# A change to a kernel

A Trainium2 kernel in raw Bass. Each change is traced through the code before it is run; then its result is given, and at the end why.

## The inputs

From the reference program:

~~~python
D_MODEL = 1024
BATCH = 1
SEQ = 512
DEPTH = 2
N_HEADS_A = 8
HEAD_DIM_A = 64
WIDTH_A = N_HEADS_A * HEAD_DIM_A
DILATED_PATTERNS = ((128, 1), (512, 4), (2048, 16))
N_POOL_GROUPS = 4
POOL_WINDOWS = (2, 4, 8, 16)
WIDTH_B = D_MODEL // 2
POOL_GROUP_DIM = WIDTH_B // N_POOL_GROUPS
MIX_WIDTH_EVEN = WIDTH_A + WIDTH_B
IN_WIDTH_EVEN = 3 * WIDTH_A + WIDTH_B
REL_BUCKETS = 32
REL_MAX_DISTANCE = 2048
N_HEADS_C = 4
INNER_C = 2 * D_MODEL
HEAD_DIM_C = INNER_C // N_HEADS_C
CONV_WIDTH = 4
QKV_BLOCK = 4
MLSTM_CHUNK = 64
D_FF = 256 * ((8 * D_MODEL // 3 + 255) // 256)
FFN_RESIDUAL = 0.5
RMS_EPS = 1e-6
N_EVEN = (DEPTH + 1) // 2
N_ODD = DEPTH // 2
kernel_name = 'hybrid_dilated_pool_mlstm_macaron'
~~~

The reference program's inputs, by name, type and shape:

~~~text
x: float32 [1, 512, 1024]
rel_bias: float32 [32, 8]
norm_gains: float32 [2, 3, 1024]
ffn_w_gate: float32 [2, 2, 1024, 2816]
ffn_w_up: float32 [2, 2, 1024, 2816]
ffn_w_down: float32 [2, 2, 2816, 1024]
ev_w_in: float32 [1, 1024, 2048]
ev_q_gain: float32 [1, 64]
ev_k_gain: float32 [1, 64]
ev_pool_w: float32 [1, 4, 128, 128]
ev_pool_scale: float32 [1, 512]
ev_w_out: float32 [1, 1024, 1024]
od_w_in: float32 [1, 1024, 4096]
od_conv_w: float32 [1, 4, 2048]
od_conv_b: float32 [1, 2048]
od_wq: float32 [1, 512, 4, 4]
od_wk: float32 [1, 512, 4, 4]
od_wv: float32 [1, 512, 4, 4]
od_w_gates: float32 [1, 6144, 8]
od_b_gates: float32 [1, 8]
od_skip: float32 [1, 2048]
od_out_gain: float32 [1, 2048]
od_w_out: float32 [1, 2048, 1024]
~~~

## The kernel

This version passes the check below. Parts that the changes do not touch are left out, as marked.

~~~python
import math
from contextlib import ExitStack
import numpy as np
import concourse.bass as bass
from concourse import mybir
F32 = mybir.dt.float32
F32R = mybir.dt.float32r
ACT = mybir.ActivationFunctionType
ALU = mybir.AluOpType
P = 128
T = 512
DM = 1024
KX = DM // P
NFFN = 4
FF = 2816
FT = FF // P
SLOTS = 4
KMAX = 8
EPS = 1e-6
HA, EA = 8, 64
# ... lines 21 to 29 left out
CT = INNER // P
HT_ = CT // HC
# ... lines 32 to 38 left out
PLAIN = (5, 4, 3, 3)
# ... lines 40 to 44 left out
TH_ = T // 2
GATE_UNIT = 8
WARM = 12
SPREAD = (4, 0, 5, 1, 6, 2, 7, 3)
C_NORM, C_CONV, C_CONVB, C_SKIP, C_GAIN, C_PSC, C_QG, C_KG, C_BG = 0, 48, 112, 128, 144, 160, 164, 165, 166
NPAR = 167
K_ID, K_ONE, K_HS, K_MASK, K_FIX, K_SEL, K_ROW = 0, 128, 256, 384, 416, 480, 516
# ... lines 52 to 108 left out
def trunk(nc, xT, par_d, cst_d, hot_d, relb_d, w3_d, wgr_d, poolw_d, pick_d, gu_d, down_d, down2_d, ein_d, eout_d,
          oin_d, oout_d, skew_d, out_d):
    ctx = ExitStack()
    with ctx:
        def sb(name, shape, dt=F32):
            return ctx.enter_context(nc.sbuf_tensor(name, shape, dt))
        def sem(name):
            return ctx.enter_context(nc.semaphore(name))
# ... lines 117 to 120 left out
        CST = sb("CST", [P, NCST])
        W3 = sb("W3", [P, 5, CT, 4])
        WP = sb("WP", [P, 2 * CT, 2 * HC])
# ... lines 124 to 129 left out
        def region(name, nbytes):
            base = nc.sbuf_base
            sb(name, [P, nbytes // 4])
            return base
        TB = T * 4
# ... lines 135 to 141 stand in the diff
        SB = KMAX * P * 4
        RING = at("RING", [P, 2 * SLOTS * KMAX * P], ring0, 0)
        RAW = [RING[:, 2 * s * KMAX * P:(2 * s + 1) * KMAX * P] for s in range(SLOTS)]
# ... lines 145 to 152 stand in the diff
        HOT = at("HOT", [P, BW], hr0, 6 * TB)
        HOTR = at("HOTR", [P, BW], hr0, 6 * TB, F32R)
        RELB = at("RELB", [P, HA], hr0, 15 * TB // 2)
        QK = at("QK", [P, 8, T], e0, 0)
        SQB = at("SQB", [P, 8, T], e0, 8 * TB)
        V = SQB
        G = at("G", [P, HA, T], e0, 16 * TB)
        U = at("U", [P, NG, PAD + T], e0, 24 * TB)
        WSUM = at("WSUM", [P, 2, PAD + T], e0, 24 * TB + NG * (PAD + T) * 4)
        POOLW = at("POOLW", [P, NG, P], e0, 31 * TB)
        ROWH = at("ROWH", [P, T], tmp0, 5 * TB, F32R)
        ROWL = at("ROWL", [P, T], tmp0, 6 * TB, F32R)
        PICK = at("PICK", [P, 8 * P], e0, 32 * TB)
        PICKR = at("PICKR", [P, 8 * P], e0, 32 * TB, F32R)
        WGR = at("WGR", [P, 3, CT, 4, 2 * HC], e0, 29 * TB)
        XM = at("XM", [P, CT, T], e0, 0)
        XC = at("XC", [P, CT, T], e0, CT * TB)
        MEM = at("MEM", [P, 2, T], e0, 2 * CT * TB, F32R)
        BD0 = at("BD0", [P, 3, HT_, P], tmp0, 5 * TB)
        YH = at("YH", [P, CT, T], e0, 0, F32R)
        YL = at("YL", [P, CT, T], e0, CT * TB, F32R)
        SZ = at("SZ", [P, CT, T], hr0, 0)
        Q = at("Q", [P, HT_, T], xr0, 0)
        AM = at("AM", [P, HT_, P], xr0, 4 * TB)
        AM0 = at("AM0", [P, HT_, P], tmp0, 2 * TB)
        PO = [0] + [sum(T - P * i for i in range(j)) for j in range(1, TT + 1)]
        PTL = at("PTL", [P, PO[TT]], xr0, 5 * TB, F32R)
        PTH = at("PTH", [P, PO[TT]], xr0, 8 * TB, F32R)
        VH = at("VH", [P, CT, T], e0, 0, F32R)
        VL = at("VL", [P, HT_, T], ring0, 6 * SB, F32R)
        BD = at("BD", [P, 3, HT_, P], xr0, 12 * TB)
        SQX = at("SQX", [P, T], xr0, 15 * TB)
# ... lines 185 to 197 stand in the diff
        PAIR = [RING[:, 4 * b * KMAX * P:4 * (b + 1) * KMAX * P] for b in range(2)]
        SQH = at("SQH", [P, T], tmp0, 2 * TB, F32R)
        SQL = at("SQL", [P, T], tmp0, 3 * TB, F32R)
# ... lines 201 to 206 left out
        PS = [BANKS[:, b, :] for b in range(8)]
        AUX = PS[4]
        x_in = [sem(f"x_in{m}") for m in range(KX)]
        half_in = [sem(f"half_in{j}") for j in range(2)]
        warm_ready, start_hi, start_lo = sem("warm_ready"), sem("start_hi"), sem("start_lo")
        par_in, cst_in, hot_in, skew_out, skew_in, prep_in, out_done = (
            sem(n) for n in ("par_in", "cst_in", "hot_in", "skew_out", "skew_in", "prep_in", "out_done"))
        weights_in = [sem(f"weights_in{s}") for s in range(SLOTS)]
        hi_ready, lo_ready, unit_done = sem("hi_ready"), sem("lo_ready"), sem("unit_done")
        bank_free = sem("bank_free")
        silu_ready, sr_ready, hh_ready, hl_ready = (sem(n) for n in ("silu_ready", "sr_ready", "hh_ready", "hl_ready"))
        xh_ready, xl_ready, sqt_ready, sq_ready = (sem(n) for n in ("xh_ready", "xl_ready", "sqt_ready", "sq_ready"))
        sq_hi, sq_lo = sem("sq_hi"), sem("sq_lo")
        norm_sum, std_ready, rstd_ready = sem("norm_sum"), sem("std_ready"), sem("rstd_ready")
        small_ready = sem("small_ready")
        bias_ready, bias_sum, bias_staged = sem("bias_ready"), sem("bias_sum"), sem("bias_staged")
        row_hi, row_lo, pick_ready, half_done, half_free = (
            sem(n) for n in ("row_hi", "row_lo", "pick_ready", "half_done", "half_free"))
        mem_clear = sem("mem_clear")
        qk_sq, qk_rows, row_std, row_rstd, qk_bcast, qk_normed = (
            sem(n) for n in ("qk_sq", "qk_rows", "row_std", "row_rstd", "qk_bcast", "qk_normed"))
        v_turned, v_ready = sem("v_turned"), sem("v_ready")
        s_done, s_shift, p_exp, p_inv, p_ready, pt_done, pt_ready, pv_done = (
            sem(n) for n in ("s_done", "s_shift", "p_exp", "p_inv", "p_ready", "pt_done", "pt_ready", "pv_done"))
        attn_hi, attn_lo, diff_ready, pool_mm, pool_hi, pool_lo = (
            sem(n) for n in ("attn_hi", "attn_lo", "diff_ready", "pool_mm", "pool_hi", "pool_lo"))
        tap0, conv_step, xc_ready, sz_ready, prep_ready = (
            sem(n) for n in ("tap0", "conv_step", "xc_ready", "sz_ready", "prep_ready"))
        gate_sum, gate_rows, fg_rows, fg_abs, log_rows = (
            sem(n) for n in ("gate_sum", "gate_rows", "fg_rows", "fg_abs", "log_rows"))
        a_rows, m_rows, mem_hi, mem_lo, sel_ready, a_turned, acol_ready = (
            sem(n) for n in ("a_rows", "m_rows", "mem_hi", "mem_lo", "sel_ready", "a_turned", "acol_ready"))
        bd_ready, item_done = sem("bd_ready"), sem("item_done")
        item_read = [sem(f"item_read{b}") for b in range(3)]
        wt_exp, wt_ready = sem("wt_exp"), sem("wt_ready")
        vh_ready, pth_ready, ptl_ready = sem("vh_ready"), sem("pth_ready"), sem("ptl_ready")
        num_done, den_abs, num_sq, ssq_step, tstd_ready, num_read = (
            sem(n) for n in ("num_done", "den_abs", "num_sq", "ssq_step", "tstd_ready", "num_read"))
        column_sum, factor_ready, den_ready = sem("column_sum"), sem("factor_ready"), sem("den_ready")
# ... lines 246 to 252 stand in the diff
        pair_in, pair_sum = ([sem(f"{n}{b}") for b in range(2)] for n in ("pair_in", "pair_sum"))
        late_in = [sem(f"late_in{s}") for s in range(SLOTS)]
        early_in, early_hi, early_lo, early_done, early_half, early_free = (
            sem(n) for n in ("early_in", "early_hi", "early_lo", "early_done", "early_half", "early_free"))
        vector_step, scalar_step, pool_step = sem("vector_step"), sem("scalar_step"), sem("pool_step")
# ... lines 258 to 271 left out
        SPREAD_BANK = (4, 5, 6, 7, 5, 4, 6, 7)
# ... lines 273 to 280 left out
        def block_banks(p):
            return 2 * (p % 2), 2 * (p % 2) + 1
        def plain_bank(f, n):
            return n + 1 if f < 2 and 4 <= n < 7 else n % 4
        def block_count(f, p):
            return sum(FT - PLAIN[i] for i in range(f)) + p - PLAIN[f]
# ... lines 287 to 293 left out
        def has_early(f, p):
            return p != ALONE[f] and 0 <= early_index(f, p) < EARLY
        def leads(f, p):
            return has_early(f, p) and (p == PLAIN[f] or not has_early(f, p - 1))
        def early_pairs(f):
            return [p for p in range(FT) if has_early(f, p)]
        def early_tiles(f, p):
            c, first = early_index(f, p) // 4, FT - LATE[f] - 12
# ... lines 302 to 312 left out
        NU = 2 * FT
        block = ctx.enter_context(nc.Block())
        @block.sync
        def _(sp):
            def load(q, j, src):
                sp.wait_ge(unit_done, 4 * q + j - 3)
                sp.dma_start(RAW[j][:, 0:src.shape[1]], src).then_inc(weights_in[j], 16)
            def load_half(q, j, src, first):
                sp.wait_ge(unit_done, 4 * q + j - 3)
                sp.dma_start(RAW[j][:].rearrange("p (m c) -> p m c", m=2),
                             src[:, :, first:first + 4 * P].rearrange("m p c -> p m c")).then_inc(weights_in[j], 16)
            def load_pair(f, p):
                b = p % 2
                sp.dma_start(ASR[:, b, 0, :], gu_d[f, 2 * p + 1, :, 0:4 * P]).then_inc(pair_in[b], 16)
                sp.dma_start(ASR[:, b, 1, :], gu_d[f, 2 * p, :, 4 * P:8 * P]).then_inc(pair_in[b], 16)
# ... lines 328 to 334 stand in the diff
                def load_early(p):
                    e = early_count(f, p)
                    if p == PLAIN[f]:
                        sp.wait_ge(unit_done, base + 4)
                    if e:
                        sp.wait_ge(early_done, e)
                    m, tiles = 2 * (early_index(f, p) % 4), early_tiles(f, p)
                    for third in early_pieces(f, p):
                        ks = [k for k in tiles if k // 8 == third]
                        first, n, at_ = ks[0] % 8 * P, len(ks) * P, (ks[0] - tiles[0]) * P
                        sp.dma_start(DRAW[:].rearrange("p (m c) -> p m c", m=2)[:, :, at_:at_ + n],
                                     down_d[f, 8 * third + m:8 * third + m + 2, :, first:first + n]
                                     .rearrange("m p c -> p m c")).then_inc(early_in, 16)
                plain = 2 * PLAIN[f]
# ... lines 349 to 355 stand in the diff
                    if n == plain + 1:
                        load_early(PLAIN[f])
                    elif n % 2 and p == ALONE[f]:
                        load_early(p + 1)
                    elif n % 2 and has_early(f, p) and not leads(f, p):
                        load_early(p)
                for m in range(KX):
                    n, tile = NU + m, PAIRED[m]
                    extra = LATE[f] - 6
                    sp.wait_ge(unit_done, base + n - 3)
                    if extra:
                        sp.dma_start(RAW[n % 4][:, 0:P], down_d[f, 8 + tile, :, 7 * P:8 * P]).then_inc(late_in[n % 4], 16)
                    sp.dma_start(RAW[n % 4][:, extra * P:LATE[f] * P], down2_d[f, tile]).then_inc(weights_in[n % 4], 16)
                if f == 0:
                    sp.wait_ge(early_done, EARLY)
                    for side in range(2):
                        rows = slice(P // 2 * side, P // 2 * side + P // 2)
                        sp.dma_start(RELB[rows, :], relb_d[0:P // 2]).then_inc(hot_in, 16)
                        sp.dma_start(HOT[rows, :], hot_d[0:P // 2]).then_inc(hot_in, 16)
                    sp.dma_start(PICK[:], pick_d).then_inc(prep_in, 16)
                    sp.dma_start(POOLW[:], poolw_d).then_inc(prep_in, 16)
                if f == 2:
                    sp.dma_start(WGR[:].rearrange("p a c o n -> p (a c o n)"), wgr_d).then_inc(prep_in, 16)
# ... lines 379 to 382 left out
            def projection(q0, n, src, after):
                with sp.Fori(1, n) as i:
# ... lines 385 to 446 left out
        def _(pe):
            def unit(q, j, kt, hi, lo, order=None, ready=None, bank=None):
                bank = j if bank is None else bank
# ... lines 450 to 452 left out
            def products(j, bank, order, n0, n1, hi, lo, ready=None):
                for n in range(n0, n1):
# ... lines 455 to 460 left out
                    last = pe.matmul(PS[bank][:], LO[j][:, c], hi(k), start=False, stop=(n == len(order) - 1))
# ... lines 462 to 498 left out
            def norm(r):
                one = SELR[:, HC:HC + 1].to_broadcast([P, P])
# ... lines 501 to 505 left out
            def bias_part(n):
# ... lines 507 to 509 left out
                if n >= 4:
                    pe.wait_ge(bias_staged, n - 3)
                h, (z0, z1) = n // 2, ((0, T), (T, BW))[n % 2]
                pe.matmul(PS[4 + n % 4][:, 0:z1 - z0], RB[:, h:h + 1].to_broadcast([P, P]),
# ... lines 514 to 538 stand in the diff
                    pe.wait_ge(bank_free, n + 2)
# ... lines 540 to 557 stand in the diff
                    e, tiles = early_count(f, p), early_tiles(f, p)
                    pe.wait_ge(early_lo, e + 1)
                    pe.wait_ge(hl_ready, 22 * f + tiles[-1] + 1)
                    if p == PLAIN[f]:
                        pe.wait_ge(bank_free, base + 2 * p + 3)
                    for half in range(2):
                        if e:
                            pe.wait_ge(early_free, 2 * e - 1 + half)
                        for k, h in enumerate(tiles):
                            col = slice((4 * half + k) * P, (4 * half + k) * P + P)
                            bank = PS[6 + half][:]
                            pe.matmul(bank, DHI[:, col], HH[:, h % 8, :], start=(k == 0), stop=False)
                            pe.matmul(bank, DHI[:, col], HL[:, h % 8, :], start=False, stop=False)
                            last = pe.matmul(bank, DLO[:, col], HH[:, h % 8, :], start=False, stop=(h == tiles[-1]))
                        last.then_inc(early_done if half else early_half, 1)
                kt = LATE[f]
                def hh(k):
                    return HH[:, (FT - kt + k) % 8, :]
                def hl(k):
                    return HL[:, (FT - kt + k) % 8, :]
# ... lines 578 to 609 left out
            def even_mixer():
# ... lines 611 to 619 left out
                def square_rows():
                    pe.wait_ge(bias_staged, 2 * HA)
                    for n, m in enumerate((0, 1, 4, 5, 2, 3, 6, 7)):
                        pe.wait_ge(qk_sq, m + 1 if n < 4 else max(m, 5) + 1)
                        group = 32 * (SPREAD.index(m) % 4)
                        last = pe.matmul(PS[5][group:group + 32, :], CST[:, K_HS + 16 * m:K_HS + 16 * m + 32],
                                         SQB[:, m, :], start=(n < 4), stop=(n >= 4))
                    last.then_inc(qk_rows, 1)
                def spread(n, part):
                    m, bank = SPREAD[n], SPREAD_BANK[n]
# ... lines 630 to 671 left out
                def turn_values(m):
# ... lines 673 to 677 left out
                    for j in range(TT):
                        last = pe.transpose(PS[4][:, j * P:j * P + P], SQB[:, 4 + m, j * P:j * P + P], ident)
# ... lines 680 to 688 left out
                def half_product(n, m, bank, k0, k1, first):
                    slot, col = n % SLOTS, m % 2 * 4 * P
                    for k in range(k0, k1):
# ... lines 692 to 694 left out
                        last = pe.matmul(PS[bank][:], LO[slot][:, c], HH[:, first + k, :], start=False, stop=(k == 3))
# ... lines 696 to 726 left out
                def turn(st):
                    _, i = STEPS[st]
                    for half in range(2):
# ... lines 730 to 733 left out
                        for j in range(i + 1):
                            last = pe.transpose(PS[2 + half][:, j * P:j * P + P],
                                                TMP[:, 2 * (st % 2) + half, j * P:j * P + P], ident)
                        last.then_inc(pt_done, 1)
                def values(st):
# ... lines 739 to 748 left out
                    for j in range(i + 1):
                        for half in range(2):
                            head = 2 * hp + half
                            last = pe.matmul(PS[6 + hp % 2][EA * half:EA * half + EA, i * P:i * P + P],
# ... lines 753 to 780 left out
            def odd_mixer():
# ... lines 782 to 784 left out
                def bank(item):
# ... lines 786 to 789 left out
                def joined(h):
                    pe.wait_ge(bd_ready, h + 1)
                    ps = bank((h, "A", 0))
                    for c in range(HT_):
                        last = pe.matmul(ps[:, c * P:c * P + P], (BD if h else BD0)[:, 0, c, :],
                                         (BD if h else BD0)[:, 1, c, :], start=True, stop=True)
                    last.then_inc(item_done, 1)
                for u in range(4, 2 * CT):
                    unit(q0 + u // 4, u % 4, KX, xh, xl)
                    m, z = u - GATE_UNIT, u - CT
                    if 0 <= m < CT and m % 2:
# ... lines 801 to 803 left out
                        for g, (tokens, tile) in enumerate(((XC, m - 1), (XC, m), (XM, m - 1), (XM, m))):
                            last = pe.matmul(AUX[32 * g:32 * g + 2 * HC, :], WP[:, g // 2 * CT + tile, :],
# ... lines 806 to 811 left out
                    if z == 12:
                        pe.wait_ge(a_rows, 1)
                        for j in range(TT):
                            last = pe.transpose(PS[6][:, HC * j:HC * j + HC], TMP[0:HC, 4, j * P:j * P + P],
# ... lines 816 to 829 left out
                def value(h, c):
                    ps = bank((h, "v", c))
                    for j in range(TT):
                        last = pe.matmul(ps[:, j * P:j * P + P], XM[:, HT_ * h + c, j * P:j * P + P],
# ... lines 834 to 842 left out
                def score(h, j):
# ... lines 844 to 846 left out
                    for c in range(HT_):
                        last = pe.matmul(ps[:, 0:T - P * j], XC[:, HT_ * h + c, j * P:j * P + P], Q[:, c, j * P:],
                                         start=(c == 0), stop=(c == HT_ - 1))
                    last.then_inc(item_done, 1)
                for h in range(HC):
# ... lines 852 to 868 left out
                    for j in range(TT):
# ... lines 870 to 872 left out
                        for c in range(HT_):
# ... lines 874 to 878 left out
                            last = pe.matmul(PS[c][:, j * P:], VL[:, c, keys], pth, start=False, stop=end)
# ... lines 880 to 884 left out
                        last = pe.matmul(PS[4][:, j * P:], one, ptl, start=False, stop=end)
# ... lines 886 to 910 left out
        def _(act):
# ... lines 912 to 957 left out
            def block_ffn(f, q0, r, after):
                base = 4 * q0
                def split(n, cols):
                    j = n % SLOTS
                    act.wait_ge(weights_in[j], 16 * ((base + n) // 4 + 1))
                    if LATE[f] == 7 and NU <= n < NU + KX:
                        act.wait_ge(late_in[j], 16 * (2 * (f - 1) + (n - NU) // SLOTS + 1))
                    act.activation(HI[j][:, cols], RAW[j][:, cols], ACT.Copy).then_inc(hi_ready, 1)
                def sums_split(p, i):
                    g = block_count(f, p)
# ... lines 968 to 971 left out
                    act.activation(ASH[:, p % 2, 2 * i:2 * i + 2, :], ASR[:, p % 2, 2 * i:2 * i + 2, :],
                                   ACT.Copy).then_inc(sum_hi, 1)
# ... lines 974 to 976 left out
                def h_high(p):
                    act.wait_ge(bank_free, base + 2 * p + 6)
                    if has_early(f, p) and p - 8 in early_tiles(f, p):
                        act.wait_ge(early_done, early_count(f, p) + 1)
                    act.activation(HH[:, p % 8, :], SG[:, p % 2, :], ACT.Copy).then_inc(hh_ready, 1)
                def early_split(p):
# ... lines 983 to 994 stand in the diff
                    split(4, whole)
                    squares_high(now)
                    form_inputs(f, 0)
# ... lines 998 to 1062 left out
                split(2 * first + 1, right)
                silu(first - 1, 1.0)
                for p in range(first, FT):
                    nxt = p + 1 if p + 1 < FT else None
# ... lines 1067 to 1083 stand in the diff
                        early_split(p)
                    silu(p, -1.0)
                    if has_early(f, p):
                        h_high(p)
                split(NU + 2, late)
                h_high(FT - 1)
# ... lines 1090 to 1099 left out
            def even_mixer():
                act.wait_ge(hot_in, 64)
                act.activation(HOTR[:], HOT[:], ACT.Copy).then_inc(bias_ready, 1)
                act.activation(RB[:], RELB[:], ACT.Copy).then_inc(bias_ready, 1)
                def staged(n):
                    h, (z0, z1) = n // 2, ((0, T), (T, BW))[n % 2]
                    act.wait_ge(bias_sum, n + 1)
                    act.activation(STG[h // 4][:, h % 4, z0:z1], PS[4 + n % 4][:, 0:z1 - z0],
                                   ACT.Copy).then_inc(bias_staged, 1)
# ... lines 1109 to 1341 left out
        def _(dve):
# ... lines 1343 to 1380 left out
            def form(f, a):
                gain, done = C_NORM + 8 * GAIN_OF[f], 4 * f + a
                dve.wait_ge(form_in, done + 1)
                dve.scalar_tensor_tensor(BFR[:, a, 0, :], X[:, a, 0:TH_], par(gain + a), MID[:, 0, :], ALU.mult,
                                         ALU.subtract).then_inc(form_step, 1)
                dve.tensor_tensor(BFR[:, a, 1, :], MID[:, 3, :], MID[:, 0, :], ALU.subtract)
                dve.wait_ge(form_step, 2 * done + 1)
                dve.scalar_tensor_tensor(BFR[:, a, 2, :], BFR[:, a, 0, :], -1.0, MID[:, 3, :], ALU.mult,
                                         ALU.subtract).then_inc(form_step, 1)
                dve.wait_ge(form_step, 2 * done + 2)
                dve.scalar_tensor_tensor(BFR[:, a, 3, :], BFR[:, a, 2, :], -1.0, MID[:, 2, :], ALU.mult,
                                         ALU.subtract).then_inc(form_made, 1)
# ... lines 1393 to 1403 left out
            def block_ffn(f, q0, r, after):
                base = 4 * q0
                def split(n, cols):
                    j = n % SLOTS
                    dve.wait_ge(hi_ready, base + n + 1)
                    dve.tensor_tensor(LO[j][:, cols], RAW[j][:, cols], HI[j][:, cols].bitcast(F32),
                                      ALU.subtract).then_inc(lo_ready, 1)
                def sums_second(p):
# ... lines 1412 to 1414 left out
                    dve.tensor_tensor(ASR[:, b, 2, :], ASR[:, b, 1, :], RAW[2 * b][:, 0:4 * P],
                                      ALU.add).then_inc(sum_made, 1)
                def sums_third(p):
                    b, g = p % 2, block_count(f, p)
                    dve.wait_ge(sum_made, 2 * g + 1)
                    dve.tensor_tensor(ASR[:, b, 3, :], ASR[:, b, 2, :], RAW[2 * b][:, 4 * P:8 * P],
                                      ALU.add).then_inc(sum_made, 1)
                def sums_split(p, i):
                    g = block_count(f, p)
                    dve.wait_ge(sum_hi, 2 * g + 1 + i)
                    dve.tensor_tensor(ASL[:, p % 2, 2 * i:2 * i + 2, :], ASR[:, p % 2, 2 * i:2 * i + 2, :],
                                      ASH[:, p % 2, 2 * i:2 * i + 2, :].bitcast(F32), ALU.subtract).then_inc(sum_lo, 1)
                def gate(p):
                    if p < PLAIN[f]:
                        src = PS[plain_bank(f, 2 * p)]
# ... lines 1430 to 1436 stand in the diff
                    if p < PLAIN[f]:
                        src = PS[plain_bank(f, 2 * p + 1)]
# ... lines 1439 to 1476 stand in the diff
                    dve.tensor_tensor(two_halves(DLO, n), two_halves(DRAW, n), two_halves(DHI, n).bitcast(F32),
                                      ALU.subtract).then_inc(early_lo, 1)
                def early_add(p, half):
                    e, m = early_count(f, p), 2 * (early_index(f, p) % 4) + half
                    dve.wait_ge(early_done if half else early_half, e + 1)
                    dve.scalar_tensor_tensor(X[:, m, :], PS[6 + half][:], 0.5, X[:, m, :], ALU.mult,
                                             ALU.add).then_inc(early_free, 1)
                whole, right = slice(0, KMAX * P), slice(4 * P, KMAX * P)
                now, first, late = GAIN_OF[f], PLAIN[f], slice(0, LATE[f] * P)
                if f == 0:
                    split(4, whole)
                    squares_low(now)
                    form(f, 0)
# ... lines 1490 to 1492 left out
                    form(f, 1)
                    form_split(f, 0)
                    split(6, whole)
                    up(0)
                    form(f, 2)
# ... lines 1498 to 1500 left out
                    up(1)
                    form(f, 3)
# ... lines 1503 to 1512 left out
                elif f == 1:
# ... lines 1514 to 1534 left out
                    up(1)
# ... lines 1536 to 1538 left out
                    up(2)
                else:
                    squares_low(now)
                    form_split(f, 2)
                    form(f, 3)
# ... lines 1544 to 1547 left out
                    up(0)
# ... lines 1549 to 1552 left out
                    up(1)
                dve.wait_ge(sum_made, 2 * block_count(f, first) + 2)
# ... lines 1555 to 1557 left out
                gate(first - 1)
                split(2 * first + 1, right)
                up(first - 1)
                for p in range(first, FT):
# ... lines 1562 to 1585 stand in the diff
                        sums_split(nxt, 1)
                        up(p)
                        early_add(p, 0)
                        split(2 * nxt + 1, right)
                        early_add(p, 1)
                    elif nxt:
                        sums_second(nxt)
# ... lines 1593 to 1602 stand in the diff
                        gate(p)
                        split(2 * nxt + 1, right)
# ... lines 1605 to 1614 stand in the diff
                        split(NU + 2, late)
                        up(p)
                split(NU + 3, late)
                def split_behind(m):
# ... lines 1619 to 1637 left out
            def even_mixer():
# ... lines 1639 to 1644 left out
                def project(n):
                    dve.wait_ge(unit_done, N_EIN + n + 1)
# ... lines 1647 to 1737 left out
            def odd_mixer():
# ... lines 1739 to 1758 left out
                for lq in range(8):
                    for j in range(SLOTS):
# ... lines 1761 to 1770 left out
                        if c == CT + 12:
                            for n in range(2):
                                dve.wait_ge(mem_hi, n + 1)
                                last = dve.tensor_tensor(MEM[32:32 + HC, n, :], TMP[0:HC, 2 + n, :],
# ... lines 1775 to 1921 left out
        def _(pool):
# ... lines 1923 to 1970 left out
            def gate_weights():
                pool.wait_ge(prep_in, 64)
                flat = [CT, 4, 2 * HC]
                for t in range(3):
                    last = pool.tensor_tensor(WGR[:, t], WGR[:, t], W3[:, t].unsqueeze(3).to_broadcast([P] + flat),
# ... lines 1976 to 1983 left out
            def block_diagonals(h):
# ... lines 1985 to 1987 left out
                for t in range(3):
                    w = W3[:, (3, 4, 2)[t], HT_ * h:HT_ * h + HT_, :].unsqueeze(2).to_broadcast([P, HT_, 32, 4])
                    out = (BD if h else BD0)[:, t].rearrange("p c (g o) -> p c g o", g=32)
                    last = pool.tensor_tensor(out, w, mask, ALU.mult)
# ... lines 1992 to 2047 left out
def lay_out(a):
    w = {}
    w["xT"] = a["x"][0].T.reshape(KX, P, T).transpose(1, 0, 2)
    gate, up, down = (a[n].reshape((NFFN,) + a[n].shape[2:]) for n in ("ffn_w_gate", "ffn_w_up", "ffn_w_down"))
# ... lines 2052 to 2091 left out
~~~

## The check

Each version is built for the chip and then run in the instruction-level simulator with its race detector on. The run must end, and the outputs must be finite and agree with the reference within bounds. A version can fail by a data race, a semaphore race, a deadlock, NaN or inf, wrong values, a read of memory that it has not written, or a refusal by the build. The simulator fills memory that was never written with NaN and refuses most reads of bytes that still belong to an earlier tile.

## Change 1, to the kernel above

~~~diff
--- before.py
+++ after.py
@@ -135,7 +135,7 @@
         ring0 = region("ring", 2 * SLOTS * KMAX * P * 4)
         xr0 = region("x_region", 16 * TB)
         hr0 = region("h_region", 16 * TB)
-        e0 = region("mixer_region", 34 * TB)
+        e0 = region("mixer_region", 35 * TB)
         tmp0 = region("tmp_region", 8 * TB)
         def at(name, shape, base, offset, dt=F32):
             return nc.alloc_sbuf_tensor_at(name, shape, dt, offset=base + offset)
@@ -145,8 +145,8 @@
         LO = [at(f"LO{s}", [P, KMAX * P], ring0, 2 * s * SB, F32R) for s in range(SLOTS)]
         HI = [at(f"HI{s}", [P, KMAX * P], ring0, (2 * s + 1) * SB, F32R) for s in range(SLOTS)]
         TMP = at("TMP", [P, 8, T], tmp0, 0)
-        XH = at("XH", [P, KX, T], xr0, 0, F32R)
-        XL = at("XL", [P, KX, T], xr0, 8 * TB, F32R)
+        XHL = at("XHL", [P, 2, KX, T], xr0, 0, F32R)
+        XH, XL = XHL[:, 0], XHL[:, 1]
         HH = at("HH", [P, 8, T], hr0, 0, F32R)
         HL = at("HL", [P, 8, T], hr0, 8 * TB, F32R)
         STG = [at(f"STG{n}", [P, HA // 2, BW], hr0, 8 * n * TB) for n in range(2)]
@@ -185,13 +185,14 @@
         SQY = at("SQY", [P, T], xr0, 21 * TB // 2)
         WT2 = at("WT2", [P, 2 * P], xr0, 15 * TB // 2)
         WT = [TMP[:, 0, :], TMP[:, 1, 0:3 * P], WT2[:], TMP[:, 1, 3 * P:T]]
-        BF = at("BF", [P, 4, 4, TH_], e0, 0, F32R)
-        BFR = at("BFR", [P, 4, 4, TH_], e0, 16 * TB)
-        BFL = at("BFL", [P, 4, 4, TH_], e0, 16 * TB, F32R)
-        ASR = at("ASR", [P, 2, 4, T], e0, 8 * TB)
-        ASL = at("ASL", [P, 2, 4, T], e0, 8 * TB, F32R)
+        BFR = at("BFR", [P, 4, 4, TH_], e0, 8 * TB)
+        BFHL = at("BFHL", [P, 2, 4, 4, TH_], e0, 0, F32R)
+        BF, BFL = BFHL[:, 0], BFHL[:, 1]
+        ASR = at("ASR", [P, 2, 4, T], e0, 16 * TB)
+        ASL = at("ASL", [P, 2, 4, T], e0, 16 * TB, F32R)
         ASH = at("ASH", [P, 2, 4, T], e0, 24 * TB, F32R)
-        MID = at("MID", [P, 4, TH_], e0, 32 * TB)
+        MID = at("MID", [P, 6, TH_], e0, 32 * TB)
+        MIDS = MID[:, 0:4, :].rearrange("p (m n) t -> p m n t", m=2)
         DRAW = at("DRAW", [P, KMAX * P], tmp0, 4 * TB)
         DLO = at("DLO", [P, KMAX * P], tmp0, 4 * TB, F32R)
         DHI = at("DHI", [P, KMAX * P], tmp0, 6 * TB, F32R)
@@ -246,7 +247,9 @@
         y_pre, y_ready, yh_ready, yl_ready = (sem(n) for n in ("y_pre", "y_ready", "yh_ready", "yl_ready"))
         one_done, five_done, six_done, seven_done = (
             sem(n) for n in ("one_done", "five_done", "six_done", "seven_done"))
-        one_copied, mid_made, three_done = (sem(n) for n in ("one_copied", "mid_made", "three_done"))
+        one_copied, five_copied, six_copied, seven_copied, three_done = (
+            sem(n) for n in ("one_copied", "five_copied", "six_copied", "seven_copied", "three_done"))
+        up_added, low_joined, gate_added = sem("up_added"), sem("low_joined"), sem("gate_added")
         form_in, form_step, form_made, form_hi, form_lo = (
             sem(n) for n in ("form_in", "form_step", "form_made", "form_hi", "form_lo"))
         sum_made, sum_hi, sum_lo = sem("sum_made"), sem("sum_hi"), sem("sum_lo")
@@ -328,7 +331,7 @@
             def first_pairs(f):
                 for p in (PLAIN[f], PLAIN[f] + 1):
                     if f == 2:
-                        sp.wait_ge(five_done, block_count(1, FT - 2 + p % 2) + 1)
+                        sp.wait_ge(seven_done, block_count(1, FT - 2 + p % 2) + 1)
                     load_pair(f, p)
             def block_ffn(f, q0, after):
                 base = 4 * q0
@@ -349,7 +352,7 @@
                 for n in range(SLOTS, NU):
                     u = n if n < plain else n ^ 1
                     if n % 2 == 0 and n // 2 >= PLAIN[f] + 2:
-                        sp.wait_ge(five_done, block_count(f, n // 2 - 2) + 1)
+                        sp.wait_ge(seven_done, block_count(f, n // 2 - 2) + 1)
                         load_pair(f, n // 2)
                     load(q0 + n // 4, n % 4, gu_d[f, u])
                     p = n // 2 - 1
@@ -514,25 +517,37 @@
                           HOTR[:, z0:z1], start=True, stop=True).then_inc(bias_sum, 1)
             def block_ffn(f, q0, r):
                 base = 4 * q0
-                def product(out, w_hi, w_lo, tokens):
-                    x_hi, x_lo = tokens
+                def product(out, w_hi, w_lo, tokens, fresh=True, shares=False):
                     for k in range(4):
                         c = slice(k * P, k * P + P)
-                        pe.matmul(out, w_hi[:, c], x_hi(k), start=(k == 0), stop=False)
-                        pe.matmul(out, w_hi[:, c], x_lo(k), start=False, stop=False)
-                        last = pe.matmul(out, w_lo[:, c], x_hi(k), start=False, stop=(k == 3))
+                        both = tokens(k)
+                        pe.matmul(out, w_hi[:, c], both[:, 0, :], start=(fresh and k == 0), stop=False,
+                                  skip_group_check=shares)
+                        pe.matmul(out, w_hi[:, c], both[:, 1, :], start=False, stop=False, skip_group_check=shares)
+                        last = pe.matmul(out, w_lo[:, c], both[:, 0, :], start=False, stop=(k == 3),
+                                         skip_group_check=shares)
+                    return last
+                def chained(bank, w_hi, w_lo, tokens, fresh):
+                    parts = bank.rearrange("p (m t) -> p m t", m=2)
+                    for k in range(4):
+                        c = slice(k * P, k * P + P)
+                        both = tokens(k)
+                        pe.matmul(parts, w_hi[:, c], both, start=(fresh and k == 0), stop=False, skip_group_check=True)
+                        last = pe.matmul(parts[:, 0, :], w_lo[:, c], both[:, 0, :], start=False, stop=(k == 3),
+                                         skip_group_check=True)
                     return last
                 def plain(tile, half):
                     t = slice(TH_ * half, TH_ * half + TH_)
-                    return (lambda k: XH[:, tile + k, t]), (lambda k: XL[:, tile + k, t])
+                    return lambda k: XHL[:, :, tile + k, t]
                 def form(i):
-                    return (lambda k: BF[:, k, i, :]), (lambda k: BFL[:, k, i, :])
+                    return lambda k: BFHL[:, :, k, i, :]
                 def summed(p, i):
                     return ASH[:, p % 2, i, :], ASL[:, p % 2, i, :]
                 def block(p):
                     n, g = base + 2 * p, block_count(f, p)
                     up, gate = 2 * (p % 2), 2 * (p % 2) + 1
                     up_bank, gate_bank = (PS[i] for i in block_banks(p))
+                    chain = PS[4 + p % 2]
                     left, right = slice(0, 4 * P), slice(4 * P, 8 * P)
                     low, high = slice(0, TH_), slice(TH_, T)
                     pe.wait_ge(lo_ready, n + 1)
@@ -540,18 +555,20 @@
                     if p == PLAIN[f]:
                         pe.wait_ge(std_ready, r + 1)
                         pe.wait_ge(form_lo, 4 * f + 4)
-                    if g:
-                        pe.wait_ge(mid_made, 5 * g - 2)
-                    product(PS[5][:, low], HI[up][:, left], LO[up][:, left], plain(0, 0)).then_inc(one_done, 1)
+                    if g >= 2:
+                        pe.wait_ge(low_joined, g if p == PLAIN[f] else g - 1)
+                    chained(chain, HI[up][:, left], LO[up][:, left], plain(0, 0), True).then_inc(one_done, 1)
                     pe.wait_ge(sum_lo, 2 * g + 1)
-                    product(PS[4][:, low], *summed(p, 0), form(1)).then_inc(seven_done, 1)
-                    product(gate_bank[:, high], *summed(p, 1), form(0)).then_inc(five_done, 1)
+                    product(up_bank[:, high], *summed(p, 1), form(0), True, True).then_inc(five_done, 1)
                     pe.wait_ge(one_copied, g + 1)
                     pe.wait_ge(sum_lo, 2 * g + 2)
-                    product(PS[5][:, low], *summed(p, 2), form(2)).then_inc(six_done, 1)
-                    product(up_bank[:, low], HI[up][:, right], LO[up][:, right], plain(4, 0)).then_inc(unit_done, 1)
-                    product(up_bank[:, high], *summed(p, 3), plain(4, 1)).then_inc(three_done, 1)
-                    pe.wait_ge(mid_made, 5 * g + 2)
+                    chained(chain, *summed(p, 2), form(2), False).then_inc(six_done, 1)
+                    pe.wait_ge(five_copied, g + 1)
+                    product(up_bank[:, low], HI[up][:, right], LO[up][:, right], plain(4, 0),
+                            False, True).then_inc(unit_done, 1)
+                    pe.wait_ge(six_copied, g + 1)
+                    chained(chain, *summed(p, 0), form(1), False).then_inc(seven_done, 1)
+                    product(up_bank[:, high], *summed(p, 3), plain(4, 1), False, True).then_inc(three_done, 1)
                     pe.wait_ge(lo_ready, n + 2)
                     product(gate_bank[:, low], HI[gate][:, right], LO[gate][:, right], form(3)).then_inc(unit_done, 1)
                 def early(p):
@@ -983,12 +1000,27 @@
                     n = len(early_tiles(f, p))
                     act.wait_ge(early_in, 16 * early_loads(f, p))
                     act.activation(two_halves(DHI, n), two_halves(DRAW, n), ACT.Copy).then_inc(early_hi, 1)
+                def halves(ap):
+                    return ap.rearrange("p (h t) -> p h t", h=2)
                 def copy_one(p):
                     g = block_count(f, p)
                     act.wait_ge(one_done, g + 1)
                     if g:
-                        act.wait_ge(mid_made, 5 * g - 1)
-                    act.activation(MID[:, 0, :], PS[5][:, 0:TH_], ACT.Copy).then_inc(one_copied, 1)
+                        act.wait_ge(up_added, 2 * g)
+                    act.activation(MIDS[:, :, 0, :], halves(PS[4 + p % 2]), ACT.Copy).then_inc(one_copied, 1)
+                def copy_five(p):
+                    up_bank, gate_bank = block_banks(p)
+                    act.wait_ge(five_done, block_count(f, p) + 1)
+                    act.activation(PS[gate_bank][:, TH_:T], PS[up_bank][:, TH_:T], ACT.Copy).then_inc(five_copied, 1)
+                def copy_six(p):
+                    act.wait_ge(six_done, block_count(f, p) + 1)
+                    act.activation(MIDS[:, :, 1, :], halves(PS[4 + p % 2]), ACT.Copy).then_inc(six_copied, 1)
+                def copy_seven(p):
+                    g = block_count(f, p)
+                    act.wait_ge(seven_done, g + 1)
+                    if g:
+                        act.wait_ge(low_joined, g)
+                    act.activation(MID[:, 4, :], PS[4 + p % 2][:, TH_:T], ACT.Copy).then_inc(seven_copied, 1)
                 whole, right = slice(0, KMAX * P), slice(4 * P, KMAX * P)
                 now, first, late = GAIN_OF[f], PLAIN[f], slice(0, LATE[f] * P)
                 if f == 0:
@@ -1067,17 +1099,27 @@
                     copy_one(p)
                     if p == first:
                         h_high(p - 1)
+                        copy_five(p)
                         early_split(p)
                     elif not has_early(f, p - 1):
+                        copy_five(p)
                         h_high(p - 1)
                     if nxt:
                         split(2 * nxt, whole)
-                        split(2 * nxt + 1, right)
+                        if p > first and has_early(f, p - 1):
+                            copy_five(p)
+                            split(2 * nxt + 1, right)
+                            copy_six(p)
+                        else:
+                            copy_six(p)
+                            split(2 * nxt + 1, right)
                         sums_split(nxt, 0)
                         sums_split(nxt, 1)
                     else:
                         split(NU, late)
+                        copy_six(p)
                         split(NU + 1, late)
+                    copy_seven(p)
                     if p == ALONE[f]:
                         early_split(p + 1)
                     elif has_early(f, p) and not leads(f, p):
@@ -1430,7 +1472,7 @@
                         dve.wait_ge(unit_done, base + 2 * p + 1)
                     else:
                         src = PS[block_banks(p)[1]]
-                        dve.wait_ge(mid_made, 5 * block_count(f, p) + 5)
+                        dve.wait_ge(gate_added, block_count(f, p) + 1)
                     dve.tensor_tensor(GT[:, p % 2, :], src[:], RSTD[:], ALU.mult).then_inc(bank_free, 1)
                 def up(p):
                     dve.wait_ge(sr_ready, 22 * f + p + 1)
@@ -1439,38 +1481,30 @@
                         dve.wait_ge(unit_done, base + 2 * p + 2)
                     else:
                         src = PS[block_banks(p)[0]]
+                        dve.wait_ge(up_added, 2 * block_count(f, p) + 2)
                     dve.tensor_tensor(SG[:, p % 2, :], src[:], GT[:, p % 2, :], ALU.mult).then_inc(bank_free, 1)
-                def mid_two(p):
-                    g = block_count(f, p)
-                    dve.wait_ge(one_copied, g + 1)
-                    dve.wait_ge(six_done, g + 1)
-                    dve.tensor_tensor(MID[:, 2, :], PS[5][:, 0:TH_], MID[:, 0, :], ALU.add).then_inc(mid_made, 1)
-                def mid_five(p):
-                    g = block_count(f, p)
-                    dve.wait_ge(mid_made, 5 * g + 1)
-                    dve.wait_ge(five_done, g + 1)
-                    dve.tensor_tensor(MID[:, 1, :], PS[block_banks(p)[1]][:, TH_:T], MID[:, 2, :],
-                                      ALU.add).then_inc(mid_made, 1)
-                def mid_three(p):
-                    g = block_count(f, p)
-                    dve.wait_ge(mid_made, 5 * g + 1)
-                    dve.wait_ge(seven_done, g + 1)
-                    dve.tensor_tensor(MID[:, 3, :], PS[4][:, 0:TH_], MID[:, 2, :], ALU.add).then_inc(mid_made, 1)
                 def halves(ap):
                     return ap.rearrange("p (h t) -> p h t", h=2)
                 def whole_up(p):
                     g = block_count(f, p)
                     bank = halves(PS[block_banks(p)[0]])
-                    dve.wait_ge(mid_made, 5 * g + 2)
+                    dve.wait_ge(six_copied, g + 1)
                     dve.wait_ge(three_done, g + 1)
-                    dve.tensor_tensor(bank, bank, MID[:, 0:2, :], ALU.add).then_inc(mid_made, 1)
+                    for part in range(2):
+                        if part:
+                            dve.wait_ge(up_added, 2 * g + 1)
+                        dve.tensor_tensor(bank, bank, MIDS[:, part, :, :], ALU.add).then_inc(up_added, 1)
+                def join_low(p):
+                    g = block_count(f, p)
+                    dve.wait_ge(seven_copied, g + 1)
+                    dve.tensor_tensor(MID[:, 5, :], PS[4 + p % 2][:, 0:TH_], MID[:, 4, :],
+                                      ALU.add).then_inc(low_joined, 1)
                 def whole_gate(p):
-                    g = block_count(f, p)
                     bank = halves(PS[block_banks(p)[1]])
-                    dve.wait_ge(mid_made, 5 * g + 3)
+                    dve.wait_ge(low_joined, block_count(f, p) + 1)
                     dve.wait_ge(unit_done, base + 2 * p + 2)
-                    dve.tensor_tensor(bank, bank, MID[:, 3, :].unsqueeze(1).to_broadcast([P, 2, TH_]),
-                                      ALU.add).then_inc(mid_made, 1)
+                    dve.tensor_tensor(bank, bank, MID[:, 5, :].unsqueeze(1).to_broadcast([P, 2, TH_]),
+                                      ALU.add).then_inc(gate_added, 1)
                 def early_split(p):
                     dve.wait_ge(early_hi, early_count(f, p) + 1)
                     n = len(early_tiles(f, p))
@@ -1562,24 +1596,15 @@
                     nxt = p + 1 if p + 1 < FT else None
                     if has_early(f, p):
                         if leads(f, p):
-                            if p > first:
-                                early_split(p)
-                            mid_two(p)
-                            mid_five(p)
-                            mid_three(p)
-                            if p == first:
-                                early_split(p)
+                            early_split(p)
                         sums_second(nxt)
                         sums_third(nxt)
                         dve.wait_ge(sum_made, 2 * block_count(f, nxt) + 2)
                         split(2 * nxt, whole)
                         if not leads(f, p):
-                            mid_two(p)
-                            mid_five(p)
-                            mid_three(p)
-                        if not leads(f, p):
                             early_split(p)
                         sums_split(nxt, 0)
+                        join_low(p)
                         whole_up(p)
                         whole_gate(p)
                         gate(p)
@@ -1593,10 +1618,8 @@
                         sums_third(nxt)
                         dve.wait_ge(sum_made, 2 * block_count(f, nxt) + 2)
                         split(2 * nxt, whole)
-                        mid_two(p)
-                        mid_five(p)
-                        mid_three(p)
                         sums_split(nxt, 0)
+                        join_low(p)
                         whole_up(p)
                         sums_split(nxt, 1)
                         whole_gate(p)
@@ -1605,10 +1628,8 @@
                         up(p)
                     else:
                         split(NU, late)
-                        mid_two(p)
-                        mid_five(p)
-                        mid_three(p)
                         split(NU + 1, late)
+                        join_low(p)
                         whole_up(p)
                         whole_gate(p)
                         gate(p)
~~~

### Trace

1. Hunks in order.
   - `mixer_region` grows from 34 to 35 TB.
   - `XH`/`XL` become views of `XHL`.
   - `BF`/`BFL` become views of `BFHL` at 0 to 16 TB, `BFR` moves to 8 TB, `ASR`/`ASL` move to 16 TB, and `MID` has 6 rows plus the view `MIDS`.
   - `mid_made` goes. `five_copied`, `six_copied`, `seven_copied`, `up_added`, `low_joined` and `gate_added` come.
   - SP waits on `seven_done` instead of `five_done`.
   - PE: new `product`, `chained` and `block`, with chain bank `PS[4 + p % 2]`.
   - ACT: `copy_one` widened, `copy_five`, `copy_six` and `copy_seven` added, with their loop places.
   - DVE: `mid_*` removed, `join_low` added, `whole_up` and `whole_gate` rewritten, `early_split` moved.

2. Layout. TB is 2048 B. `BFHL` is 2·4·4·256·4 = 32768 B = 16 TB. Its second half starts at 8 TB, exactly `BFR`, so `form_split` still works in place. `ASR` takes 16 to 24, `ASH` 24 to 32, `MID` 6·1024 B = 3 TB, ending at 35. Nothing overlaps inside the FFN. `MID` rows 4 and 5 lie past `PICK` and `MEM`, which end at 34. Growth is 2 KiB.

3. Arithmetic. `chained` puts hi·hi + lo·hi in the low half and hi·lo in the high half. After one, `MIDS[:, :, 0, :]` fills rows 0 and 2 with the two parts of P1. After six, rows 1 and 3 hold the parts of P1+P6. `whole_up` adds rows 0,1 and then 2,3: the low half gains P1, the high half P1+P6. The high half already holds P5+P3, so the old sum `MID[:, 1, :]` = P5+P6+P1 is matched. After seven the chain is P1+P6+P7. Row 4 takes its high part and row 5 the sum, which both gate halves receive as before. `copy_five` gives gate high its P5.

4. Do the accumulate flags hold? Five runs with `fresh=True` into `up_bank` high and clears that bank's bits. The low product uses `False`, so its first pass finds clear bits and overwrites; three then adds onto five. The PSUM page of the Trainium skill gives this idiom: `first_mm` only on the first group there, with disjoint columns. On the chain, one starts over 512 columns, so six and seven add everywhere. The gate product starts afresh and clears bits of `gate_bank`, not data, so the ACT-written high half survives. Closed.

5. PSUM collisions on up and gate banks. PE writes `up_bank` low only after `wait_ge(five_copied, g + 1)`, so ACT's read is finished. `copy_five` writes `gate_bank` after `five_done`, itself after `bank_free` n+2. `h_high` shows `up(p)` makes the count base+2p+6, so n+2 means `up(p-2)`, and the earlier `gate(p-2)`, are done. `whole_up` waits for `three_done`, the last PE write there. `whole_gate` waits for `unit_done` base+2p+2.

6. Chain banks. Six waits for `one_copied`, seven for `six_copied`, and `join_low` for `seven_copied`. Block g reuses the bank of g-2 and needs g-1 joins: it waits for `g - 1`, or all g on a new FFN's first block. With f=0, g=0 and 1 use PS[5] and PS[4] for the first time as chains. A plain user of PS[5] is n=4, pair 2; p=5 waits past `up(3)`. For f=1, p=4 uses PS[4] and the next block PS[5], past `up(3)`. The norm is covered by `std_ready`.

7. `MID` reuse. `copy_one(p)` waits for `up_added` 2g, so both `whole_up(p-1)` adds have read rows 0 to 3; `copy_six` follows on ACT. Row 4 is guarded by `low_joined` g. Row 5 is rewritten by `join_low(p)`: has `whole_gate(p-1)` finished reading it? `gate(p-1)` waited for `gate_added` on DVE first. The two adds of `whole_up` are separated by `up_added` 2g+1, and `up` waits for 2g+2. The VectorE page warns that the drain does not protect a same-engine read-after-write; these waits do.

8. `ASR` reuse. Slots 0 and 1 are read by seven and five; five precedes seven, and matmuls complete in program order, so `seven_done` covers both. Slots 2 and 3 are rewritten by DVE for p+1, after `whole_up(p-1)` waited for `three_done`, later than six.

9. Is `copy_five` issued exactly once? At `first`: in the first branch, and `p > first` excludes the second. With no early p-1: the `elif`. With early p-1 and p > first: inside `if nxt`. At p=21 it needs `has_early(20)` false. `early_index` and `EARLY`, on which it rests, are left out, but `early_tiles` speaks of groups of 4 indices and SP's loads of thirds, so about twelve early pairs, ending well before 20; the old code also reached `h_high(20)` only there.

10. Deadlock, middle trip. DVE runs sums and split for nxt, `early_split`, `sums_split(nxt, 0)`, then `join_low(p)`. ACT runs `copy_one`, split, `copy_five`, split, `copy_six`, `sums_split`, `copy_seven`, `early_split`. Of DVE, ACT's sums need only its earlier sums. PE block p needs `sum_lo` 2g+2, from DVE's preceding iteration. DVE's non-leading `early_split` needs ACT's, after `copy_seven(p)`, which needs `low_joined` g, already given. No cycle.

11. First and last trips. At `first`, DVE's `early_split` precedes the sums, as before. ACT's follows `copy_five(first)`, which needs sums and forms made before the loop, so it proceeds. At p=21, the loads for NU and NU+1 need `unit_done` of pair 20 only, so `copy_six` and `copy_seven` are reached.

12. Region neighbours. `ASR` now overlies `G` in the even mixer instead of `SQB`/`V`. The lines placing `first_pairs(1)` are left out. In the odd mixer both places lie under `YH` or `YL`. After `f == 0`, `PICK` is loaded behind late units that need the last `h`, hence after the last `MID` read. The bank choice of the late products is also left out; a use of PS[5] before `join_low(21)` is not shown.

13. Operands. `copy_five` is ACT, PSUM to PSUM in fp32. The adds have one PSUM input each. Chained matmuls write 512 columns, one bank. `skip_group_check` is a builder argument; the Trainium skill does not say more.

14. Weighing. No printed line yields a fault. The riskiest new access is ACT's `copy_five`, touching two banks between PE products; `five_copied` before the low product and `bank_free` n+2 close it. Residual risk lies in the unseen first load of `ASR` over `G` and the late banks. The forecast is a pass.

Verdict before the run: it passes the check (chance of passing: 75 in 100).

### Result

The version deadlocked.

~~~text
DeadlockException: Deadlock detected!
simulate(): machine quiescent with 44 timeline(s) still parked — deadlock:
  core 0 I-13765: parked on SemWait { wait: SyncWait { sync_type: semaphore, id: 216, ant_name: Some("seven_done"), wait_mode: sem_ge_imm, wait_value: Some(17), wait_reg: None }, receive_overhead_ns: 4 }
  core 0 I-16940: parked on SemWait { wait: SyncWait { sync_type: semaphore, id: 220, ant_name: Some("seven_copied"), wait_mode: sem_ge_imm, wait_value: Some(17), wait_reg: None }, receive_overhead_ns: 7 }
  core 0 I-20374: parked on SemWait { wait: SyncWait { sync_type: semaphore, id: 128, ant_name: Some("silu_ready"), wait_mode: sem_ge_imm, wait_value: Some(22), wait_reg: None }, receive_overhead_ns: 35 }
  core 0 I-292: parked on SemWait { wait: SyncWait { sync_type: semaphore, id: 126, ant_name: Some("unit_done"), wait_mode: sem_ge_imm, wait_value: Some(43), wait_reg: None }, receive_overhead_ns: 0 }
  core 0 I-3156: parked on SemWait { wait: SyncWait { sync_type: semaphore, id: 218, ant_name: Some("five_copied"), wait_mode: sem_ge_imm, wait_value: Some(17), wait_reg: None }, receive_overhead_ns: 29 }
[cut]
~~~

## Trying a fix

PE waits for `five_copied` 17, which is `g + 1` at p=21 of f=0, where `block_count` is 16. ACT is parked on `seven_done` 17, in `copy_seven(21)`, so it has passed every place for `copy_five(21)`. DVE's `join_low(21)` waits for `seven_copied` 17, and SP's wait for `unit_done` 43 is n=46. The `silu_ready` waiter follows; the message is cut. The change put `copy_five` in the `elif not has_early(f, p - 1)` and inside `if nxt`, but not in the last trip's `else`. The parked waits show that `has_early(0, 20)` holds, contrary to step 9, so neither place runs at p=21. A repair has to issue it exactly once, before `copy_seven(21)`. The `else`, before `copy_six(p)`, mirrors the middle trips. The other two copies stand in every branch.

~~~diff
--- before.py
+++ after.py
@@ -1118,4 +1118,6 @@
                     else:
                         split(NU, late)
+                        if has_early(f, p - 1):
+                            copy_five(p)
                         copy_six(p)
                         split(NU + 1, late)
~~~

`copy_five(21)` needs only `five_done` 17, already given before PE's wait, and `split(NU, late)` needs units of pair 20 only. The condition is the complement of the `elif`, so no FFN issues the copy twice. No storage or count changes. What remains is what the deadlock hid: late products possibly using the chain bank PS[5] before `join_low(21)`, and `ASR` loaded over `G` from left-out lines. These weigh moderately against a pass. Chance of passing: 73 in 100.

The patched version failed with a data race.

~~~text
RaceCondition: Single-core race (core 0)
WRITE(BFR_96) without proper synchronization with prior op READ(YH_82) which is PE instruction #8390, but this WRITE is only synchronized with PE instructions through #8363.
Prior Instruction I-10828 :  PE Matmult out=[dt.float32@BANKS_set:[[4096, 128], [1, 512]]] in=[dt.float32r@YH_82_set+4096:[[8192, 128], [1, 512]], dt.float32r@LO0_50_set:[[1024, 128], [1, 128]]] start_tensor_calc=False stop_tensor_calc=False tile_size=(128, 128) tile_position=(0, 0) 
[cut]
~~~

### A second try, on top of the first

The deadlock is gone; a race that it hid now shows. The message is cut. A write of `BFR` is ordered behind PE only through #8363, while matmul #8390 reads `YH` at element offset 4096, tile 8 of 512 columns, with `LO0`. `YH` starts at `e0`, so that tile lies at 8 TB, where the change moved `BFR`. Before, `BFR` was at 16 TB, over tiles 0 to 7 of `YL`. Likely the last projection units read only tiles 8 to 15, and `form` starts before they end. This repair keeps one operand over both parts, yet gives `BFR` its old bytes. A `BFHL` axis of eight `k` rows, with four used, steps 16 TB: `BF` at 0, `BFL` at 16. `ASR` and `ASL` return to 8 TB, which also lifts them off `G`.

~~~diff
--- before.py
+++ after.py
@@ -186,9 +186,9 @@
         WT2 = at("WT2", [P, 2 * P], xr0, 15 * TB // 2)
         WT = [TMP[:, 0, :], TMP[:, 1, 0:3 * P], WT2[:], TMP[:, 1, 3 * P:T]]
-        BFR = at("BFR", [P, 4, 4, TH_], e0, 8 * TB)
-        BFHL = at("BFHL", [P, 2, 4, 4, TH_], e0, 0, F32R)
-        BF, BFL = BFHL[:, 0], BFHL[:, 1]
-        ASR = at("ASR", [P, 2, 4, T], e0, 16 * TB)
-        ASL = at("ASL", [P, 2, 4, T], e0, 16 * TB, F32R)
+        BFR = at("BFR", [P, 4, 4, TH_], e0, 16 * TB)
+        BFHL = at("BFHL", [P, 2, 8, 4, TH_], e0, 0, F32R)
+        BF, BFL = BFHL[:, 0, 0:4], BFHL[:, 1, 0:4]
+        ASR = at("ASR", [P, 2, 4, T], e0, 8 * TB)
+        ASL = at("ASL", [P, 2, 4, T], e0, 8 * TB, F32R)
         ASH = at("ASH", [P, 2, 4, T], e0, 24 * TB, F32R)
         MID = at("MID", [P, 6, TH_], e0, 32 * TB)
~~~

`BF`, `BFR`, `BFL`, `ASR` and `ASL` again lie where the passing kernel had them, so left-out waits cover their first writes. `BFHL[:, :, k, i, :]` steps 8192 elements between its parts, within the 16-bit field, and touches no `ASR` byte. `BFHL` spans 32 TB, which ends at `MID`; `mixer_region` stays at 35. The risks are a race check that takes the operand as one span across `ASR`, and a further hidden fault in the last FFN. Chance of passing: 82 in 100.

The patched version passed the check.

The run confirms both hunks together; the patched version was not run on a chip. It cures both faults: the missing increment is supplied, and `BFR` has its old bytes again. It gives up the change's new places for `BFR`, `ASR` and `ASL`, while the chained operand stays. That the last projection units read only tiles 8 to 15 was a guess at left-out lines. `ASR` and `ASL` could not stay at 16 TB once `BFR` and `BFL` were back there, for they would share bytes inside the FFN. Their place over `G` drew no report in the run that raced on `BFR`, which had already passed the even mixer and FFN 1; its outputs were not compared.

## Why change 1 failed

The rule for the hang: a wait that every block runs, for a count that rises by one each block, needs one increment per block, whichever branch the block takes. It comes from `block(p)` on PE and from ACT's loop. The former kernel had no `five_copied`; DVE's `mid_five` took its count straight from PE and stood in all three branches. A chip would hang too; the Trainium skill's page on debugging hangs lists unsatisfiable semaphore waits as a cause (not run).

The rule for the race: a write over bytes that another name still covers must be ordered after the last read under that name. Moving a buffer moves it out from under waits that were right for its old bytes. `BFR` and `YH` are names for bytes of one region, and no printed wait of `form` names a count of the projection. Before the change, the order that the left-out lines give sufficed for the old place. With that place restored, the check passes.

The trace in hindsight. Step 9 asked the right question and closed it wrongly: "about twelve early pairs, ending well before 20".

The printed lines give 16. The late product takes `LATE[f]` tiles, 6 or 7 by the printed tests, leaving 16 or 15 of 22. `DHI` holds four tiles for each of two halves, so four groups are needed. Each takes four pairs, by `m = 2 * (early_index(f, p) % 4)`. In FFN 0 the pairs from `PLAIN` 5 to 20 number exactly 16, and 21 has no successor.

Its support, that the old code "also reached `h_high(20)` only there", is false: ACT's loop prints `if has_early(f, p): h_high(p)`, which serves 20 a trip earlier.

Step 10 tested "No cycle" on a middle trip. Step 11 rightly has `copy_seven` reached at p=21, but did not ask whether it can finish: PE gives `seven_done` only after its wait for `five_copied`.

Step 2 checked overlaps "inside the FFN". Step 12 looked at the neighbours of `ASR` and `MID`, but not at `BFR`, whose move from `YL` to `YH` bytes is the second fault. Step 14 left a residual risk in `ASR` and the late banks; the faults lay elsewhere. Its "No printed line yields a fault" is false for the hang.

To carry over. When a new per-block semaphore is incremented from several loop branches, evaluate every branch condition for the last block and count one increment per wait. Derive a hidden predicate's range from the capacities and indices that are printed. For every buffer that moves, list the other names on its new bytes and find the wait behind their last reads.
